# A change to a kernel

A Trainium2 kernel in raw Bass. Each change is traced through the code before it is run; then its result is given, and at the end why.

## The inputs

From the reference program:

~~~python
D_MODEL = 1024
BATCH = 1
SEQ = 512
DEPTH = 2
N_A = DEPTH // 2
N_B = DEPTH - N_A
N_VRES = max(N_A - 1, 0)
HEAD_DIM = 64
N_HEADS = D_MODEL // HEAD_DIM
D_FF = 4 * D_MODEL
DECAY_LORA = 64
AAA_LORA = 64
MV_LORA = 32
GATE_LORA = 160
Q_BLOCK = 128
N_MOD = 6
NORM_EPS = 1e-6
GN_EPS = 64e-5
L2_EPS = 1e-12
CTX_LEN = 256
GRID_W = 64
N_MIXERS = 2
EXPAND = 2
D_INNER = EXPAND * D_MODEL
MLSTM_HEADS = 4
MLSTM_HEAD_DIM = D_INNER // MLSTM_HEADS
CHUNK = 64
CONV_K = 3
FOURIER_GROUPS = 8
FOURIER_GROUP_DIM = D_INNER // FOURIER_GROUPS
N_MLSTM_LAYERS = (DEPTH + 1) // 2
N_FOURIER_LAYERS = DEPTH // 2
LAST_MLSTM = ((DEPTH - 1) // N_MIXERS) * N_MIXERS
EPS = 1e-6
H = MLSTM_HEADS
DH = MLSTM_HEAD_DIM
_drawn_inputs = setup_inputs
def setup_inputs(seed=0):
    out = dict(first_inputs(seed))
    for name, value in second_inputs(seed + 1).items():
        if name != "x":
            out[name + "_2"] = value
    return out
def setup_inputs(seed=0):
    import zlib
    import numpy as np
    out = dict(_drawn_inputs(seed))
    spreads = {}
    factors = {'rw_w1': 8.0,
     'rw_w2': 8.0,
     'rw_kk': 3.925,
     'rw_ka': 3.745,
     'rw_lnw': 4.175,
     'rw_lnb': 6.234,
     'kv_norm_g': 8.0,
     'kv_mod_b': 8.0,
     'kv_kg': 8.0,
     'fx_qg': 8.0,
     'm_conv_b_2': 2.97,
     'm_b_i_2': 8.0}
    for name, (base, spread) in spreads.items():
        noise = np.random.default_rng([zlib.crc32(name.encode()), seed]).standard_normal(out[name].shape)
        drawn = base * np.exp(spread * noise) if base else spread * noise
        out[name] = __import__('jax').numpy.asarray(drawn.astype(out[name].dtype))
    for name, factor in factors.items():
        out[name] = (out[name] * factor).astype(out[name].dtype)
    return out
~~~

## The kernel

This version passes the check below. Parts that the changes do not touch are left out, as marked.

~~~python
from contextlib import ExitStack
import numpy as np
import concourse.bass as bass
from concourse import mybir
F32 = mybir.dt.float32
F32R = mybir.dt.float32r
ACT = mybir.ActivationFunctionType
ALU = mybir.AluOpType
AX = mybir.AxisListType
ds = bass.ds
P = 128
T = 512
D = 1024
KT = D // P
# ... lines 15 to 18 left out
ET = E2 // P
CH = 64
NC = T // CH
BLK = 2048
# ... lines 23 to 29 stand in the diff
def cols(v):
    return np.ascontiguousarray(np.asarray(v).reshape(-1, P).T)
def blocks(w, width=256, kt=8):
    w = np.asarray(w)
# ... lines 34 to 43 left out
def stream(x):
    def mlp(i):
        up, down = x["mlp_up"][i], x["mlp_down"][i]
# ... lines 47 to 82 left out
    for h in range(4):
        c, after = slice(512 * h, 512 * (h + 1)), slice(512 * (h + 1), 512 * (h + 2))
        gate = np.zeros((1, P, 12, P), wif.dtype)
        for t in range(3):
            for d in range(2):
                part = wif[d, t, c].reshape(4, P, 8).transpose(1, 0, 2)
# ... lines 89 to 105 left out
def vectors(x):
# ... lines 107 to 118 left out
    pair = [cols(x[n][0]) for n in ("rw_kk", "rw_ka", "rw_rk", "rw_lnw", "rw_lnb")]
# ... lines 120 to 126 left out
    bias = np.zeros((P, 1), np.float32)
# ... lines 128 to 134 left out
def constants():
# ... lines 136 to 141 left out
    up, upi = same * (i[:, None] < i[None]), same * (i[:, None] <= i[None])
# ... lines 143 to 145 left out
    c["keep"] = np.tile(np.arange(T) % CH != 0, (P, 1))
# ... lines 147 to 160 left out
def layout(x):
    seq = stream(x)
    vec, con = vectors(x), constants()
# ... lines 164 to 173 left out
    vat, cat = {}, {}
    for table, parts in ((vat, vec), (cat, con)):
        at = 0
# ... lines 177 to 186 left out
class Engine:
    def __init__(self, book, name):
        self.book, self.name, self.latest = book, name, None
        self.made, self.took = {}, {}
    def up(self, sem):
        self.made[sem] = self.made.get(sem, 0) + 1
        self.latest = sem
        return sem, 1
# ... lines 195 to 202 left out
    def last(self):
        return self.latest, self.book.base.get(self.latest, 0) + self.made[self.latest]
    def need(self, sem, k=1):
        self.took[sem] = self.took.get(sem, 0) + k
        return sem, self.book.base.get(sem, 0) + self.took[sem]
    def again(self, sem):
        n = self.took.get(sem, 0)
        self.took[sem] = n + 1
        if isinstance(n, int) and n == 0:
            return []
        return [(sem, self.book.base.get(sem, 0) + n)]
    def loop(self, e, n, body):
        made, took, latest = dict(self.made), dict(self.took), self.latest
        body(Dry(), 0)
        dm = {s: v - made.get(s, 0) for s, v in self.made.items()}
        dt = {s: v - took.get(s, 0) for s, v in self.took.items()}
        def at(start, step, i):
            return {s: start.get(s, 0) + (i * step[s] if step[s] else 0) for s in step}
        self.latest = latest
        with e.Fori(0, n) as i:
            self.made, self.took = at(made, dm, i), at(took, dt, i)
            body(e, i)
        self.made, self.took = at(made, dm, n), at(took, dt, n)
class Book:
    def __init__(self, nc, ctx):
        self.nc, self.ctx, self.base, self.sems = nc, ctx, {}, {}
        self.engines = [Engine(self, n) for n in ("pe", "act", "dve", "pool", "sp")]
    def sem(self, name):
        if name not in self.sems:
            self.sems[name] = self.ctx.enter_context(self.nc.semaphore(name))
        return self.sems[name]
# ... lines 234 to 238 left out
def program(nc, A, out, plan, vat, cat, stop=None):
    ctx = ExitStack()
    with ctx:
        book = Book(nc, ctx)
        PE, AC, VE, GP, SP = book.engines
        sem = book.sem
        def fixed(name, shape, dt=F32):
            return ctx.enter_context(nc.sbuf_tensor(name, shape, dt))
# ... lines 247 to 253 left out
        vec = fixed("vec_sb", [P, A["vec"].shape[1]])
# ... lines 255 to 268 left out
        def tiles(name, at, n=None, dt=F32, shape=None):
            shape = shape or [P, n, T]
            words = int(np.prod(shape[1:]))
            assert at * T + words <= NT * T, (name, at, words, NT)
            if name not in named:
                named[name] = nc.alloc_sbuf_tensor_at(name, shape, dt, offset=off0 + at * 2048)
            return named[name]
        ps = ctx.enter_context(nc.psum_tensor("ps", [P, 8, 512], F32))
# ... lines 277 to 279 left out
        def C(name):
            at, width = cat[name]
            return con[:, at:at + width]
        ident, ones, head = C("ident"), C("ones"), C("head")
# ... lines 284 to 299 left out
        def settle(e):
            e.nop(nofuse=True)
# ... lines 302 to 365 left out
        acc_free = [sem(f"acc_free{b}") for b in range(NACC)]
# ... lines 367 to 425 left out
        def norm_pe(e, bank_no, n=T):
            e.wait_ge(*PE.need(sem("square_added"), KT - 1))
            e.matmul(ps[:, bank_no, :n], ones, rms[:, 1, :n], start=True, stop=True).then_inc(*PE.up(sem("square_sum")))
        def norm_act(e, src, bank_no, shift=None, n=T, hi=None):
# ... lines 430 to 434 left out
            e.activation(rms[:, 0, :n], ps[:, bank_no, :n], ACT.Sqrt, bias=C("epsn"),
                         scale=1.0 / D).then_inc(*AC.up(sem("rms")))
            if hi is not None:
                for k in range(KT):
                    e.wait_ge(*AC.need(sem("scaled")))
                    e.activation(hi(k), nt[:, k % 2, :n], ACT.Identity,
                                 bias=shift(k)).then_inc(*AC.up(sem("rounded")))
        def norm_dve(e, src, gain, shift=None, n=T, hi=None, lo=None, plain=None):
# ... lines 443 to 507 left out
                sp.dma_start(vec[:], A["vec"]).then_inc(*SP.up16(sem("vec_loaded")))
# ... lines 509 to 553 left out
        w_sb, a_sb, r_sb, k_sb, v_sb = (tiles(n, 33 + 8 * j, KT) for j, n in enumerate(
# ... lines 555 to 558 left out
        with nc.Block() as block:
# ... lines 560 to 583 left out
            def _(dve):
# ... lines 585 to 598 left out
                def hidden_low(x, lo, hi):
                    dve.wait_ge(*VE.need(sem("hid_high")))
                    dve.tensor_tensor(lo, x, hi.bitcast(F32), ALU.subtract).then_inc(*VE.up(sem("hid_ready")))
# ... lines 602 to 605 left out
                for n in range(2):
                    rr = slice(64 * n, 64 * n + 64)
# ... lines 608 to 613 left out
            def _(act):
                def high(buf, tiles_=range(KT)):
                    for k in tiles_:
                        act.wait_ge(*AC.need(sem("mixed")))
                        act.activation(buf[0][:, k], mix[:, k % 2], ACT.Copy).then_inc(*AC.up(sem("mix_high")))
                def read_out(dst, func, bias=0.0, rows=slice(0, P)):
                    b = bank()
                    act.wait_ge(*AC.need(acc_ready))
                    act.activation(dst, ps[rows, b], func, bias=bias).then_inc(*AC.up(acc_free[b]))
                def hidden(x, func, hi, rows=slice(0, P)):
                    read_out(x, func, rows=rows)
                    act.wait_ge(*AC.last())
                    act.activation(hi, x, ACT.Copy).then_inc(*AC.up(sem("hid_high")))
# ... lines 627 to 630 left out
                for n, func in enumerate((ACT.Tanh, ACT.Copy)):
                    rr = slice(64 * n, 64 * n + 64)
                    hidden(hid[rr, 0], func, hidh[rr, 0], rr)
                high(A_)
                for to, buf in ((k_sb, B_), (v_sb, A_)):
                    for k in range(KT):
# ... lines 637 to 639 left out
                        else:
                            read_out(to[:, k], ACT.Copy)
                            high(buf, (k,))
                for k in range(KT):
                    read_out(w_sb[:, k], ACT.Sigmoid, V("w0", k))
                for k in range(KT):
                    read_out(a_sb[:, k], ACT.Sigmoid, V("a0", k))
                for n in range(2):
# ... lines 648 to 659 stand in the diff
        xav = work("xav", 2, [P, 4, 2, P])
# ... lines 661 to 681 stand in the diff
            return buf[:, ds(i, 1)].rearrange("p a t -> p (a t)")
        def chunks(ap):
            return ap.rearrange("p (c t) -> p c t", t=CH)
        with nc.Block() as block:
# ... lines 686 to 717 left out
            def _(pe):
                n_act, n_dve = WKV_ACT, WKV_DVE
                def turn_of(e, i, conditions=COND_TURN):
                    ready, last, made = {}, {}, {"a": 0, "v": 0}
                    seen, wanted = {"a": 0, "v": 0}, []
                    def wait_for_wanted():
                        for to, s, tot in (("a", ev_a, n_act), ("v", ev_v, n_dve)):
                            latest = max([n for t, n in wanted if t == to] + [0])
                            if latest > seen[to]:
                                e.wait_ge(s, book.base.get(s, 0) + i * tot + latest)
                                seen[to] = latest
                        wanted.clear()
                    if not isinstance(i, int) or i:
                        e.wait_ge(ev_a, book.base.get(ev_a, 0) + i * n_act)
                        e.wait_ge(ev_v, book.base.get(ev_v, 0) + i * n_dve)
                    def unit(name, to, products, n=256, transpose=False):
                        b = wkv_bank[name]
                        if b in last:
                            wanted.append(last[b])
                        wait_for_wanted()
                        o = products(b)
                        made[to] += 1
                        ready[name] = last[b] = (to, made[to])
                        o.then_inc(*PE.up(to_act if to == "a" else to_dve))
# ... lines 742 to 761 left out
                    taken = [0]
                    def cond_block():
                        if taken[0] == conditions:
                            return
                        k = taken[0]
                        taken[0] += 1
                        e.wait_ge(*PE.need(sem("cond_summed")))
                        for j in range(2):
# ... lines 770 to 785 stand in the diff
                            return vs[:, c].rearrange("p a t -> p (a t)")
                        G = range(2)
                        for g in G:
                            mats("GB", "v", g, 512, (m(bb), arw))
                        for g in G:
                            mats("GA", "v", g, 256, (m(ar, 0), m(bb)))
                        for g in G:
                            turned("BT", "a", g, m(bb))
# ... lines 794 to 845 left out
                        yb = wkv_bank["Y", half]
# ... lines 847 to 851 left out
                        for c in range(4):
# ... lines 853 to 859 left out
                            unit(("S", half, c), "v", state)
                            yc = ps[:, yb, c * P:(c + 1) * P]
                            e.matmul(yc, fg[:, c, 1], abrb[:, c, 1], start=True, stop=False)
                            e.matmul(yc, vt[:, c], akrk[:, c, 1], start=False, stop=False)
                            o = e.matmul(yc, old, adt[:, c], start=False, stop=True)
# ... lines 865 to 891 stand in the diff
                                "p a t -> p (a t)")), ACT.Copy)
                        o.then_inc(*AC.up(sem("v_twice")))
                        for name, to in (("BT", bt), ("AT", xav), ("KT", kt), ("A2", a2), ("A2T", a2t), ("AV", xav),
                                         ("A4", ad), ("A4T", adt), ("A8", a2), ("TD", a2t), ("M", ad), ("MT", adt),
                                         ("M2", a2), ("FG", fg)):
                            for g in range(2):
                                cc = slice(2 * g, 2 * g + 2)
                                n = 512 if name == "FG" else 256
                                if name == "FG":
                                    dst = to[:, cc].rearrange("p c a t -> p (c a t)")
                                elif name == "AT":
                                    dst = to[:, cc, 0]
                                elif name == "AV":
                                    dst = to[:, cc, 1]
                                else:
                                    dst = to[:, cc].rearrange("p c t -> p (c t)")
                                src = ps[:, b[name, half, g], :n]
                                if name in ("AT", "AV"):
# ... lines 910 to 968 stand in the diff
                            return ps[:, b[name, half, g], :n]
                        def bc(z, k, n):
                            return z.rearrange("p (a n) -> p a n", a=1).broadcast_to([P, k, n])
                        def add(name, g, to, other):
                            e.wait_ge(*VE.need(to_dve))
                            taken(e.tensor_tensor(to[:, cc(g)], src(name, g).rearrange("p (c t) -> p c t", c=2),
                                                  other, ALU.add))
                        def masked(name, g, to, mask):
                            e.wait_ge(*VE.need(to_dve))
                            return e.tensor_tensor(to, src(name, g).rearrange("p (c t) -> p c t", c=2), mask, ALU.mult)
                        for g in range(2):
                            e.wait_ge(*VE.need(to_dve))
# ... lines 981 to 988 left out
                        for g in range(2):
                            e.wait_ge(*VE.need(to_dve))
# ... lines 991 to 993 left out
                        for g in range(2):
                            taken(masked("VT", g, vt[:, cc(g)], bc(head, 2, P)))
                        for name in ("P2", "P3", "P4", "Q", "T"):
                            for g in range(2):
                                add(name, g, pt, pt[:, cc(g)])
                        for g in range(2):
                            add("PHI", g, ad, bc(ident, 2, P))
                        for g in range(2):
# ... lines 1002 to 1020 stand in the diff
            n = [c for _, m, c in plan if m == name][0]
            lo, hi = part[0], part[1] or n
            q = firsts[name][1] + lo
            if hi - lo <= 2:
                for j in range(hi - lo):
                    block_of(e, q + j, 0, xhi, xlo, nk, width, **kw)
# ... lines 1027 to 1033 left out
        def add_to_x(e, gate, n=KT):
            def four(f, i):
                for j in range(4):
# ... lines 1037 to 1039 left out
                    f.scalar_tensor_tensor(xt, ps[:, b], gate(4 * i + j), xt, ALU.mult,
                                           ALU.add).then_inc(*VE.up(acc_free[b]))
# ... lines 1042 to 1044 left out
        with nc.Block() as block:
# ... lines 1046 to 1058 left out
            def _(act):
                for k in range(KT):
                    act.wait_ge(*AC.need(acc_free[k % NACC]))
                    act.activation(hh[:, k], yg[:, k % 2], ACT.Copy).then_inc(*AC.up(sem("rounded")))
                act.dma_start(x_sb[:], A["xT"]).then_inc(*AC.up16(sem("x_again")))
            @block.vector
            def _(dve):
# ... lines 1066 to 1076 left out
                chain = sem("dve")
# ... lines 1078 to 1130 left out
                            pe.wait_ge(*PE.need(sem("mid_ready"), KT))
# ... lines 1132 to 1147 left out
                                for w in AC.again(sem("mid_ready")):
# ... lines 1149 to 1168 left out
                                                ALU.subtract).then_inc(*VE.up(sem("mid_ready")))
# ... lines 1170 to 1181 left out
        with nc.Block() as block:
# ... lines 1183 to 1211 left out
            def _(dve):
                VE.skip(acc_ready, KT + 1)
                chain = sem("dve")
# ... lines 1215 to 1257 left out
        with nc.Block() as block:
            @block.tensor
            def _(pe):
# ... lines 1261 to 1263 left out
                def two_heads(e, i):
                    for j in range(2):
# ... lines 1266 to 1269 left out
                        o.then_inc(*PE.up(sem("qk_sum")))
# ... lines 1271 to 1282 left out
            def _(act):
                def two_heads(e, i):
                    for j, src in enumerate((q_sb, kk_sb)):
                        e.wait_ge(sem("qk_sum"), book.base[sem("qk_sum")] + 2 * i + j - 1)
                        settle(e)
                        e.activation(qk_sq[:, j], one_of(src, i), ACT.Square).then_inc(*AC.up(sem("qk_squared")))
                AC.loop(act, KT, two_heads)
                act.wait_ge(sem("qk_sum"), book.base[sem("qk_sum")] + 2 * KT)
                act.activation(qk_rms[:], ps[:, 5:7, :64], ACT.Sqrt, bias=C("epsn"),
                               scale=1.0 / 64).then_inc(*AC.up(sem("qk_rms")))
                for h in range(16):
                    act.wait_ge(*AC.need(acc_ready))
                    act.activation(fall[:, h], ps[:, h % 4], ACT.Copy).then_inc(*AC.up(acc_free[h % 4]))
                act.wait_ge(*AC.need(sem("qk_rows"), 2))
                act.activation(rows[:], ps[:16, 5:7], ACT.Copy).then_inc(*AC.up(sem("rows_ready")))
            @block.vector
            def _(dve):
# ... lines 1300 to 1302 left out
                dve.reciprocal(qk_rms[:], qk_rms[:]).then_inc(*VE.up(sem("qk_inverse")))
        qn, kn = tiles("qn", 24, shape=[P, T]), tiles("kn", 25, shape=[P, T])
        vp = tiles("vp", 28, shape=[P, 4, P])
        otile = tiles("otile", 29, shape=[P, T])
        sc, pr = tiles("sc", 64, 4), tiles("pr", 68, 2)
        ptr = tiles("ptr", 70, 4)
        oh, ol = tiles("oh", 48, KT, F32R), tiles("ol", 32, KT, F32R)
# ... lines 1310 to 1316 stand in the diff
        phase_start()
        scored, read, turned_read = sem("scores"), sem("scores_read"), sem("turned_read")
        with nc.Block() as block:
            @block.tensor
            def _(pe):
                def prepare(e):
                    e.wait_ge(*PE.need(sem("pair_ready")))
# ... lines 1324 to 1327 left out
                def scores(e, i, n, free=None):
                    h, t = items[n]
                    rr = slice(64 * h, 64 * h + 64)
                    if free is not None:
                        e.wait_ge(read, book.base.get(read, 0) + NI * i + free + 1)
                    e.matmul(ps[:, score_bank[n], :P * (t + 1)], qn[rr, P * t:P * t + P], kn[rr, :P * (t + 1)],
                             start=True, stop=True).then_inc(*PE.up(scored))
                def turned(e, i, n):
                    h, t = items[n]
                    e.wait_ge(*PE.need(sem("p_ready")))
                    if n >= 2:
                        e.wait_ge(turned_read, book.base.get(turned_read, 0) + NI * i + n - 1)
# ... lines 1340 to 1342 left out
                def values(e, i, h):
                    rr = slice(64 * h, 64 * h + 64)
                    if h == 0:
                        e.wait_ge(*PE.need(sem("v_copied")))
                        e.wait_ge(sem("o_gated"), book.base.get(sem("o_gated"), 0) + 2 * i)
                    e.wait_ge(turned_read, book.base.get(turned_read, 0) + NI * i + 4 * h + 4)
# ... lines 1349 to 1351 left out
                def turn_of(e, i, more=True):
                    scores(e, i, 2)
                    for n in range(NI):
                        if n + 3 < NI:
                            scores(e, i, n + 3, n)
                        elif more and n == 5:
                            prepare(e)
                        elif more:
                            scores(e, i, n - 6, n)
                        if n == 4:
                            values(e, i, 0)
                        turned(e, i, n)
                    values(e, i, 1)
# ... lines 1365 to 1370 left out
            def _(act):
                def select(e, i):
                    for h in range(2):
                        src = ident[:16, ds(2 * i + h, 1)] if not isinstance(i, int) else ident[:16, 2 * i + h:2 * i + h + 1]
                        o = e.activation(pair_sel[:, 64 * h:64 * h + 64], src.broadcast_to([16, 64]), ACT.Copy)
                    o.then_inc(*AC.up(sem("pair_ready")))
                def exp(e, n):
# ... lines 1378 to 1382 left out
                def turn_of(e, i, more=True):
                    for n, (h, t) in enumerate(items):
                        if n + 1 < NI:
                            exp(e, n + 1)
                        elif more:
                            exp(e, 0)
                        e.wait_ge(*AC.need(sem("p_turned")))
                        e.activation(ptr[:, 0:t + 1, P * t:P * t + P], ps[:, 4 + n % 2, :P * (t + 1)].rearrange(
                            "p (s t) -> p s t", t=P), ACT.Copy).then_inc(*AC.up(turned_read))
                        if n == 0:
                            e.activation(vp[:], vtok[:, :, ds(i * P, P)], ACT.Copy).then_inc(*AC.up(sem("v_copied")))
                        if n == 1 and more:
                            select(e, i + 1)
# ... lines 1396 to 1400 left out
            def _(dve):
                chain = sem("dve")
                dve.tensor_scalar(qgs[:], V("qg", 0), 0.125, None, ALU.mult).then_inc(*VE.up(chain))
                dve.wait_ge(*VE.last())
                def step(e, o, s=chain):
                    o.then_inc(*VE.up(s))
                    e.wait_ge(*VE.last())
# ... lines 1408 to 1430 left out
                def gate(e, i, h):
                    rr = slice(64 * h, 64 * h + 64)
                    e.wait_ge(*VE.need(sem("o_done")))
                    step(e, e.tensor_tensor(otile[rr], ps[rr, 6], one_of(g_sb, i)[rr], ALU.mult), sem("o_gated"))
                def turn_of(e, i, more=True):
                    for n in range(NI):
                        divide(e, n)
                        if n + 2 < NI:
                            softmax(e, i, n + 2)
                        elif more:
                            softmax(e, i + 1, n - 6)
                        if n == 5 and more:
                            prepare(e, i + 1)
                        if n == 5:
                            gate(e, i, 0)
                    gate(e, i, 1)
                    step(e, e.tensor_copy(one_of(oh, i), otile[:]))
                    step(e, e.tensor_tensor(one_of(ol, i), otile[:], one_of(oh, i).bitcast(F32), ALU.subtract))
# ... lines 1449 to 1492 left out
        for src, gain_no, shift, part, n in ((x_sb, 5, ada0[:, 0, 0:8], LAT, T), (ctx_sb, 6, ada0[:, 1, 0:8],
                                                                                   slice(0, TX), TX)):
# ... lines 1495 to 1515 left out
        HM = 4
# ... lines 1517 to 1538 left out
            def taken(what, h, n):
                return acc_taken, book.base.get(acc_taken, 0) + place[what, h, n] + 1
# ... lines 1541 to 1694 left out
                def step(o, s=None):
                    o.then_inc(*VE.up(s or sem("dve")))
                    dve.wait_ge(*VE.last())
# ... lines 1698 to 1755 left out
                def spread(i, n):
                    if n == 0 and i >= 2:
                        pe.wait_ge(*PE.need(sem("h_dev")))
                    if n >= 2 or (i == 1 and n == 0):
                        pe.wait_ge(*PE.need(sem("spread_taken"), 1 if n else 2))
                    rr = slice(32 * (n // 2), 32 * (n // 2) + 4)
                    one = ident[rr, 32 * (n // 2) + i:32 * (n // 2) + i + 1].broadcast_to([4, P])
                    pe.matmul(ps[:, 6 + n % 2], one, nrow[rr, n % 2], start=True, stop=True).then_inc(*PE.up(sem("spread")))
# ... lines 1764 to 1810 left out
                    act.wait_ge(*AC.need(sem("spread")))
# ... lines 1812 to 1868 left out
                def step(o, s=None):
                    o.then_inc(*VE.up(s or sem("dve")))
                    dve.wait_ge(*VE.last())
# ... lines 1872 to 2123 left out
def kernel(**inputs):
# ... lines 2125 to 2127 left out
    arrays, plan, vat, cat = layout(x)
    nc = bacc.Bacc("TRN2", target_bir_lowering=False, num_devices=1)
    A = {n: nc.dram_tensor(n, a.shape, F32, kind="ExternalInput").ap() for n, a in arrays.items()}
# ... lines 2131 to 2135 left out
~~~

## The check

Each version is built for the chip and then run in the instruction-level simulator with its race detector on. The run must end, and the outputs must be finite and agree with the reference within bounds. A version can fail by a data race, a semaphore race, a deadlock, NaN or inf, wrong values, a read of memory that it has not written, or a refusal by the build. The simulator fills memory that was never written with NaN and refuses most reads of bytes that still belong to an earlier tile.

## Change 1, to the kernel above

~~~diff
--- before.py
+++ after.py
@@ -23,7 +23,9 @@
 RAW, SPL = 2, 2
 COND_TURN = 12
 NACC = 4
-LAGGED = (*(f"acc_free{b}" for b in range(NACC)), "mat_by_act", "mat_by_dve", "mid_ready", "qk_sum", "qk_sum",
+LAGGED = (*(f"{n}{j}" for n in ("kk_squared", "kk_summed", "scale_used", "centred", "bonus_used", "y_summed")
+            for j in range(2)), "scale_spread",
+          *(f"acc_free{b}" for b in range(NACC)), "mat_by_act", "mat_by_dve", "mid_ready", "qk_sum", "qk_sum",
           "o_gated", "gt_used0", "gt_used1", "gt_used2", "gt_used3")
 HALF = 0.6065306597126334
 NORM_EPS, GN_EPS = 1e-6, 64e-5
@@ -648,12 +650,11 @@
                     hidden(hidg[:, n], ACT.Sigmoid, sgh[:, n])
         if stop == "proj":
             return finish_debug([w_sb, a_sb, r_sb, k_sb, v_sb])
-        w = iter([0, 1, 2, 3] + list(range(8, 33)))
+        w = iter(range(8, 33))
         def work(name, n=1, shape=None):
             at = [next(w) for _ in range(n)]
             assert at[-1] - at[0] == n - 1
             return tiles(name, at[0], n, shape=shape or [P, 4, P])
-        t1, t2, t3, t4 = (work(f"t{j}", shape=[P, T]) for j in range(1, 5))
         ar = work("ar", 2, [P, 4, 2, P])
         abrb = work("abrb", 2, [P, 4, 2, P])
         akrk = work("akrk", 2, [P, 4, 2, P])
@@ -661,21 +662,26 @@
         fg = work("fg", 2, [P, 4, 2, P])
         bb, kb, bt, kt, vt, ad, adt, aot, pt, a2, a2t = (work(n) for n in (
             "bb", "kb", "bt", "kt", "vt", "ad", "adt", "aot", "pt", "a2", "a2t"))
-        kkn, wc, yt = (work(n, shape=[P, T]) for n in ("kkn", "wc", "yt"))
         st = work("st", shape=[P, 2, P])
-        pv = fixed("pv", [P, 5])
+        wend = fixed("wend", [P, NC * KT])
+        pair_sel = fixed("pair_sel", [16, P])
+        (kraw, ksq, cum, prev), (ep, en, e3, kkn) = ([tiles(n, at + 2 * j, 2) for j, n in enumerate(names_)]
+                                                     for at, names_ in ((10, ("kraw", "ksq", "cum", "prev")),
+                                                                        (20, ("ep", "en", "e3", "kkn"))))
+        gain = tiles("gain", 0, 2)
+        inv, inv_row = tiles("inv", 2, shape=[P, 64]), tiles("inv_row", 3, shape=[16, T])
+        tb, ysq, zb = (tiles(n, 10 + 2 * j, 2) for j, n in enumerate(("tb", "ysq", "zb")))
         to_act, to_dve, ev_a, ev_v = sem("mat_for_act"), sem("mat_for_dve"), sem("mat_by_act"), sem("mat_by_dve")
         vs = tiles("vs", 73, shape=[P, 4, 2, CH])
         WKV_STEPS = ("GB", "GA", "BT", "GK", "AT", "KT", "VT", "A2", "A2T", "AV", "P2", "A4", "A4T", "P3", "A8", "P4",
                      "TD", "M", "MT", "Q", "M2", "T", "FG", "PHI", "E")
         WKV_DVE_STEPS = ("GB", "GA", "GK", "VT", "P2", "P3", "P4", "Q", "T", "PHI", "E")
-        WKV_ACT = 2 * (2 * (len(WKV_STEPS) - len(WKV_DVE_STEPS)) + 1) + 2
-        WKV_DVE = 2 * (2 * len(WKV_DVE_STEPS) + 4) + 2
-        wkv_order = ["norm", "bonus"]
+        WKV_ACT = 2 * (2 * (len(WKV_STEPS) - len(WKV_DVE_STEPS)) + 1)
+        WKV_DVE = 2 * (2 * len(WKV_DVE_STEPS) + 4)
+        wkv_order = []
         for half in range(2):
             wkv_order += [(n, half, g) for n in WKV_STEPS for g in range(2)] + [("Y", half)]
             wkv_order += [("S", half, c) for c in range(4)]
-        wkv_order += ["mean", "var"]
         wkv_bank = {n: j % 7 for j, n in enumerate(wkv_order)}
         phase_start()
         def tile_of(buf, i):
@@ -770,16 +776,11 @@
                             o = e.matmul(ps[:, 7, ds(i * 2 * COND_TURN + 2 * k + j, 1)], csum[:, k, j * P:(j + 1) * P],
                                          ones[:, 0:1], start=True, stop=True)
                         o.then_inc(*PE.up(sem("cond_taken")))
-                    def headsum(name, to, src):
-                        unit(name, to, lambda b: e.matmul(ps[:, b], head, src[:], start=True, stop=True))
-                    e.wait_ge(*PE.need(sem("kk_squared")))
-                    headsum("norm", "a", t1)
-                    e.wait_ge(*PE.need(sem("rk_ready")))
-                    headsum("bonus", "v", t2)
                     def m(buf, part=None):
                         return (lambda c: buf[:, c]) if part is None else (lambda c: buf[:, c, part])
                     for half in range(2):
                         e.wait_ge(*PE.need(sem("bd_ready")))
+                        e.wait_ge(*PE.need(sem("kb_ready")))
                         def arw(c):
                             return ar[:, c].rearrange("p a t -> p (a t)")
                         def vdup(c):
@@ -865,27 +866,60 @@
                         o.then_inc(*PE.up(to_act))
                         made["a"] += 1
                         last[yb] = ("a", made["a"])
-                    wanted.append(last[yb])
-                    headsum("mean", "v", yt)
-                    e.wait_ge(*PE.need(sem("y_squared")))
-                    headsum("var", "a", t1)
                     assert made == {"a": n_act, "v": n_dve}, made
+                def head_squares(e, i, j, src, bank_no, s):
+                    for t in range(4):
+                        o = e.matmul(ps[:, bank_no, ds(2 * (2 * i + j) + 16 * t, 2)], src[:, j, P * t:P * t + P],
+                                     head[:, 0:P:64], start=True, stop=True)
+                    o.then_inc(*PE.up(s))
+                def inverse_rows():
+                    pe.wait_ge(*PE.need(sem("inverse")))
+                    for t in range(4):
+                        o = pe.transpose(ps[:16, 6, P * t:P * t + P], inv[:, 16 * t:16 * t + 16], ident)
+                    o.then_inc(*PE.up(sem("rows_turned")))
+                def spread(e, j):
+                    e.wait_ge(*PE.need(sem("pair_ready")))
+                    for w_ in PE.again(sem(f"scale_used{j}")):
+                        e.wait_ge(*w_)
+                    e.matmul(ps[:, j], pair_sel[:], inv_row[:], start=True, stop=True).then_inc(*PE.up(sem("scale_spread")))
+                def kk_sums(e, i):
+                    for j in range(2):
+                        e.wait_ge(*PE.need(sem(f"kk_squared{j}")))
+                        head_squares(e, i, j, ksq, 5, sem(f"kk_summed{j}"))
+                PE.loop(pe, KT // 2, kk_sums)
+                inverse_rows()
+                PE.loop(pe, KT // 2, lambda e, i: (spread(e, 0), spread(e, 1)))
                 PE.loop(pe, KT - 1, turn_of)
                 turn_of(pe, KT - 1, conditions=0)
+                pe.wait_ge(ev_a, book.base.get(ev_a, 0) + KT * WKV_ACT)
+                pe.wait_ge(ev_v, book.base.get(ev_v, 0) + KT * WKV_DVE)
+                def y_sums(e, i):
+                    for j in range(2):
+                        for w_ in PE.again(sem(f"centred{j}")):
+                            e.wait_ge(*w_)
+                        e.matmul(ps[:, j], head, tile_of(w_sb, 2 * i + j), start=True,
+                                 stop=True).then_inc(*PE.up(sem("mean_ready")))
+                    for j in range(2):
+                        e.wait_ge(*PE.need(sem("rk_ready")))
+                        for w_ in PE.again(sem(f"bonus_used{j}")):
+                            e.wait_ge(*w_)
+                        e.matmul(ps[:, 2 + j], head, tb[:, j], start=True, stop=True).then_inc(*PE.up(sem("bonus_ready")))
+                    for j in range(2):
+                        e.wait_ge(*PE.need(sem("y_squared")))
+                        head_squares(e, i, j, ysq, 5, sem(f"y_summed{j}"))
+                PE.loop(pe, KT // 2, y_sums)
+                inverse_rows()
+                PE.loop(pe, KT // 2, lambda e, i: (spread(e, 0), spread(e, 1)))
             @block.scalar
             def _(act):
-                def copy(e, to, bank_no, n=256, func=ACT.Copy, own=ev_a, **kw):
-                    e.wait_ge(*AC.need(to_act))
-                    e.activation(to, ps[:, bank_no, :n], func, **kw).then_inc(*AC.up(own))
-                def turn_of(e, i):
+                def diagonal_k(e, i, half):
+                    for h in range(2):
+                        rr = slice(64 * h, 64 * h + 64)
+                        settle(e)
+                        o = e.activation(kb[rr, :, rr], chunks(tile_of(k_sb, i)[rr, 256 * half:256 * half + 256]), ACT.Copy)
+                    o.then_inc(*AC.up(sem("kb_ready")))
+                def turn_of(e, i, more=True):
                     b = wkv_bank
-                    e.wait_ge(*AC.need(sem("kr_ready")))
-                    e.activation(t1[:], kkn[:], ACT.Square).then_inc(*AC.up(sem("kk_squared")))
-                    copy(e, t1[:], b["norm"], T, ACT.Sqrt)
-                    e.wait_ge(*AC.need(sem("cum_ready")))
-                    e.activation(wc[:], t4[:], ACT.Exp).then_inc(*AC.up(sem("exp")))
-                    e.activation(t4[:], t4[:], ACT.Exp, scale=-1.0).then_inc(*AC.up(sem("exp")))
-                    e.activation(t3[:], t3[:], ACT.Exp).then_inc(*AC.up(sem("exp")))
                     for half in range(2):
                         for a in range(2):
                             o = e.activation(vs[:, :, a], chunks(v_sb[:, ds(i, 1), half * 256:half * 256 + 256].rearrange(
@@ -910,59 +944,130 @@
                                     src = src.rearrange("p (c t) -> p c t", c=2)
                                 e.wait_ge(*AC.need(to_act))
                                 e.activation(dst, src, ACT.Copy).then_inc(*AC.up(ev_a))
+                        if half == 0 or more:
+                            diagonal_k(e, i + half, 1 - half)
                         e.wait_ge(*AC.need(to_act))
+                        settle(e)
                         for h in range(2):
-                            o = e.activation(chunks(yt[64 * h:64 * h + 64, half * 256:(half + 1) * 256]),
+                            o = e.activation(chunks(tile_of(w_sb, i)[64 * h:64 * h + 64, half * 256:(half + 1) * 256]),
                                              ps[64 * h:64 * h + 64, b["Y", half]].rearrange(
                                                  "p (c t) -> p c t", c=4)[:, :, 64 * h:64 * h + 64], ACT.Copy)
                         o.then_inc(*AC.up(ev_a))
-                    e.wait_ge(ev_v, book.base.get(ev_v, 0) + i * WKV_DVE + WKV_DVE)
-                    e.activation(t1[:], yt[:], ACT.Square).then_inc(*AC.up(sem("y_squared")))
-                    copy(e, t2[:], b["var"], T, ACT.Sqrt, bias=C("epsg"), scale=1.0 / 64)
-                AC.loop(act, KT, turn_of)
+                def select(e, i, j):
+                    e.wait_ge(sem("scale_spread"), book.base[sem("scale_spread")] + uses[0] + 2 * i + j)
+                    settle(e)
+                    for h in range(2):
+                        o = e.activation(pair_sel[:, 64 * h:64 * h + 64],
+                                         ident[:16, ds(4 * i + 2 * j + h, 1)].broadcast_to([16, 64]), ACT.Copy)
+                    o.then_inc(*AC.up(sem("pair_ready")))
+                def inverse_rows(s, eps):
+                    act.wait_ge(*s)
+                    act.activation(inv[:], ps[:, 5, :64], ACT.Sqrt, **eps).then_inc(*AC.up(sem("norms")))
+                    act.wait_ge(*AC.need(sem("rows_turned")))
+                    act.activation(inv_row[:], ps[:16, 6], ACT.Copy).then_inc(*AC.up(sem("none")))
+                    act.wait_ge(*AC.last())
+                def all_of(s):
+                    return s, book.base.get(s, 0) + KT // 2
+                uses = [0]
+                def kk_squares(e, i):
+                    for j in range(2):
+                        e.wait_ge(*AC.need(sem("kk_raw")))
+                        for w_ in AC.again(sem(f"kk_summed{j}")):
+                            e.wait_ge(*w_)
+                        e.activation(ksq[:, j], kraw[:, j], ACT.Square).then_inc(*AC.up(sem(f"kk_squared{j}")))
+                AC.loop(act, KT // 2, kk_squares)
+                act.wait_ge(*all_of(sem("kk_summed0")))
+                inverse_rows(all_of(sem("kk_summed1")), {})
+                def factors(e, i):
+                    for j in range(2):
+                        select(e, i, j)
+                        e.wait_ge(*AC.need(sem("cum_ready")))
+                        for to, src, f in ((ep, cum, -HALF), (en, cum, HALF), (e3, prev, -HALF)):
+                            e.activation(to[:, j], src[:, j], ACT.Exp, scale=f).then_inc(*AC.up(sem("exp")))
+                AC.loop(act, KT // 2, factors)
+                act.wait_ge(*AC.need(sem("diagonals_clear")))
+                diagonal_k(act, 0, 0)
+                AC.loop(act, KT - 1, turn_of)
+                turn_of(act, KT - 1, more=False)
+                def y_squares(e, i):
+                    for j in range(2):
+                        e.wait_ge(*AC.need(sem(f"centred{j}")))
+                        for w_ in AC.again(sem(f"y_summed{j}")):
+                            e.wait_ge(*w_)
+                        settle(e)
+                        e.activation(ysq[:, j], tile_of(w_sb, 2 * i + j), ACT.Square).then_inc(*AC.up(sem("y_squared")))
+                AC.loop(act, KT // 2, y_squares)
+                act.wait_ge(*all_of(sem("y_summed0")))
+                inverse_rows(all_of(sem("y_summed1")), {"bias": C("epsg"), "scale": 1.0 / 64})
+                uses[0] = KT
+                AC.loop(act, KT // 2, lambda e, i: (select(e, i, 0), select(e, i, 1)))
             @block.vector
             def _(dve):
                 chain = sem("dve")
-                for buf in (ar[:], bb[:], kb[:]):
-                    dve.memset(buf, 0.0).then_inc(*VE.up(chain))
-                def turn_of(e, i):
+                at = vat["pair"][0]
+                def pv(i, n):
+                    return vec[:, ds(i * 5 + at + n, 1)]
+                def own(e):
+                    e.wait_ge(*VE.last())
+                def inverse(eps):
+                    dve.wait_ge(*VE.need(sem("norms")))
+                    if eps:
+                        dve.tensor_scalar(inv[:], inv[:], 1e-12, None, ALU.max).then_inc(*VE.up(chain))
+                        dve.wait_ge(*VE.last())
+                    dve.reciprocal(inv[:], inv[:]).then_inc(*VE.up(sem("inverse")))
+                def kk_raw(e, i):
+                    for j in range(2):
+                        for w_ in VE.again(sem(f"kk_squared{j}")):
+                            e.wait_ge(*w_)
+                        e.tensor_scalar(kraw[:, j], tile_of(k_sb, 2 * i + j), pv(2 * i + j, 0), None,
+                                        ALU.mult).then_inc(*VE.up(sem("kk_raw")))
+                VE.loop(dve, KT // 2, kk_raw)
+                inverse(True)
+                def products(e, i):
+                    for j in range(2):
+                        wx = tile_of(w_sb, 2 * i + j)
+                        e.tensor_tensor_scan(cum[:, j], C("keep"), wx, 0.0, ALU.mult, ALU.add).then_inc(*VE.up(chain))
+                        own(e)
+                        e.tensor_tensor(prev[:, j], cum[:, j], wx, ALU.subtract).then_inc(*VE.up(sem("cum_ready")))
+                    for j in range(2):
+                        g = 2 * i + j
+                        kx, rx, wx, ax = (tile_of(z, g) for z in (k_sb, r_sb, w_sb, a_sb))
+                        e.wait_ge(*VE.need(sem("scale_spread")))
+                        e.scalar_tensor_tensor(kkn[:, j], kx, pv(g, 0), ps[:, j], ALU.mult,
+                                               ALU.mult).then_inc(*VE.up(sem(f"scale_used{j}")))
+                        e.tensor_scalar(gain[:, j], ax, -1.0, pv(g, 1), ALU.add, ALU.mult).then_inc(*VE.up(chain))
+                        own(e)
+                        e.scalar_tensor_tensor(kx, gain[:, j], 1.0, kx, ALU.add, ALU.mult).then_inc(*VE.up(chain))
+                        e.tensor_tensor(ax, kkn[:, j], ax, ALU.mult).then_inc(*VE.up(chain))
+                        e.wait_ge(*VE.need(sem("exp"), 3))
+                        e.tensor_copy(wend[:, ds(NC * g, NC)], ep[:, j, CH - 1::CH]).then_inc(*VE.up(chain))
+                        e.scalar_tensor_tensor(wx, kkn[:, j], -1.0, e3[:, j], ALU.mult, ALU.mult).then_inc(*VE.up(chain))
+                        e.tensor_tensor(rx, rx, ep[:, j], ALU.mult).then_inc(*VE.up(chain))
+                        own(e)
+                        e.tensor_tensor(ax, ax, en[:, j], ALU.mult).then_inc(*VE.up(chain))
+                        e.tensor_tensor(kx, kx, en[:, j], ALU.mult).then_inc(*VE.up(chain))
+                        own(e)
+                VE.loop(dve, KT // 2, products)
+                for buf in (ar, bb, kb):
+                    dve.memset(buf[:], 0.0).then_inc(*VE.up(sem("diagonals_clear") if buf is kb else chain))
+                dve.wait_ge(*VE.last())
+                def diagonal(e, i, half, n):
+                    h, what = n % 2, n // 2
+                    rr = slice(64 * h, 64 * h + 64)
+                    src = chunks(tile_of((w_sb, r_sb, a_sb)[what], i)[rr, 256 * half:256 * half + 256])
+                    dst = bb[rr, :, rr] if what == 2 else ar[rr, :, what, rr]
+                    e.tensor_copy(dst, src).then_inc(*VE.up(sem("bd_ready") if n == 5 else chain))
+                for n in range(6):
+                    diagonal(dve, 0, 0, n)
+                def turn_of(e, i, more=True):
                     b = wkv_bank
-                    kx, rx, vx, wx, ax = (tile_of(z, i) for z in (k_sb, r_sb, v_sb, w_sb, a_sb))
                     def step(o, s=chain):
                         o.then_inc(*VE.up(s))
                         e.wait_ge(*VE.last())
                     def taken(o):
                         o.then_inc(*VE.up(ev_v))
-                    at = vat["pair"][0]
-                    step(e.tensor_copy(pv[:], vec[:, ds(i * 5 + at, 5)]))
                     e.memset(st[:, 0], 0.0).then_inc(*VE.up(chain))
-                    e.tensor_scalar(kkn[:], kx, pv[:, 0:1], None, ALU.mult).then_inc(*VE.up(sem("kr_ready")))
-                    e.tensor_scalar(t3[:], wx, -HALF, None, ALU.mult).then_inc(*VE.up(chain))
-                    step(e.tensor_scalar(t2[:], ax, -1.0, pv[:, 1:2], ALU.add, ALU.mult))
-                    e.tensor_tensor_scan(t4[:], C("keep"), t3[:], 0.0, ALU.mult, ALU.add).then_inc(*VE.up(chain))
-                    step(e.scalar_tensor_tensor(kx, t2[:], 1.0, kx, ALU.add, ALU.mult))
-                    e.tensor_tensor(t3[:], t4[:], t3[:], ALU.subtract).then_inc(*VE.up(sem("cum_ready")))
-                    e.scalar_tensor_tensor(t2[:], rx, pv[:, 2:3], kx, ALU.mult,
-                                           ALU.mult).then_inc(*VE.up(sem("rk_ready")))
-                    e.wait_ge(ev_a, book.base.get(ev_a, 0) + i * WKV_ACT + 1)
-                    step(e.tensor_scalar(t1[:], t1[:], 1e-12, None, ALU.max))
-                    step(e.reciprocal(t1[:], t1[:]))
-                    step(e.tensor_tensor(kkn[:], kkn[:], t1[:], ALU.mult))
-                    step(e.tensor_tensor(ax, kkn[:], ax, ALU.mult))
-                    e.wait_ge(*VE.need(to_dve))
-                    taken(e.tensor_tensor(wx, ps[:, b["bonus"]], vx, ALU.mult))
-                    e.wait_ge(*VE.need(sem("exp"), 3))
                     for half in range(2):
-                        for h in range(2):
-                            rr, tc = slice(64 * h, 64 * h + 64), slice(256 * half, 256 * half + 256)
-                            def part(z):
-                                return chunks(z[rr, tc])
-                            e.scalar_tensor_tensor(ar[rr, :, 0, rr], part(kkn[:]), -1.0, part(t3[:]), ALU.mult,
-                                                   ALU.mult)
-                            e.tensor_tensor(ar[rr, :, 1, rr], part(rx), part(wc[:]), ALU.mult)
-                            e.tensor_tensor(bb[rr, :, rr], part(ax), part(t4[:]), ALU.mult)
-                            o = e.tensor_tensor(kb[rr, :, rr], part(kx), part(t4[:]), ALU.mult)
-                        o.then_inc(*VE.up(sem("bd_ready")))
                         def cc(g):
                             return slice(2 * g, 2 * g + 2)
                         def src(name, g, n=256):
@@ -1002,19 +1107,45 @@
                             add("E", g, adt, ar[:, cc(g), 1])
                         for c in range(4):
                             e.wait_ge(*VE.need(to_dve))
-                            tl = (4 * half + c) * CH + CH - 1
-                            taken(e.tensor_scalar(st[:, (c + 1) % 2], ps[:, b["S", half, c], :P], wc[:, tl:tl + 1],
-                                                  None, ALU.mult))
-                    e.wait_ge(*VE.need(to_dve))
-                    e.scalar_tensor_tensor(yt[:], ps[:, b["mean"]], -1.0 / 64, yt[:], ALU.mult,
-                                           ALU.add).then_inc(*VE.up(ev_v))
-                    e.wait_ge(*VE.last())
-                    e.wait_ge(ev_a, book.base.get(ev_a, 0) + i * WKV_ACT + WKV_ACT)
-                    step(e.reciprocal(t2[:], t2[:]))
-                    step(e.tensor_tensor(yt[:], yt[:], t2[:], ALU.mult))
-                    step(e.tensor_scalar(yt[:], yt[:], pv[:, 3:4], pv[:, 4:5], ALU.mult, ALU.add))
-                    step(e.tensor_tensor(rx, yt[:], wx, ALU.add))
-                VE.loop(dve, KT, turn_of)
+                            taken(e.tensor_scalar(st[:, (c + 1) % 2], ps[:, b["S", half, c], :P],
+                                                  wend[:, ds(NC * i + 4 * half + c, 1)], None, ALU.mult))
+                            if c < 3 and (half == 0 or more):
+                                diagonal(e, i + half, 1 - half, 2 * c)
+                                diagonal(e, i + half, 1 - half, 2 * c + 1)
+                        own(e)
+                VE.loop(dve, KT - 1, turn_of)
+                turn_of(dve, KT - 1, more=False)
+                def centre(e, i):
+                    for j in range(2):
+                        rx, kx = (tile_of(z, 2 * i + j) for z in (r_sb, k_sb))
+                        e.scalar_tensor_tensor(tb[:, j], rx, pv(2 * i + j, 2), kx, ALU.mult,
+                                               ALU.mult).then_inc(*VE.up(sem("rk_ready")))
+                    for j in range(2):
+                        yx = tile_of(w_sb, 2 * i + j)
+                        e.wait_ge(*VE.need(sem("mean_ready")))
+                        e.scalar_tensor_tensor(yx, ps[:, j], -1.0 / 64, yx, ALU.mult,
+                                               ALU.add).then_inc(*VE.up(sem(f"centred{j}")))
+                    for j in range(2):
+                        vx = tile_of(v_sb, 2 * i + j)
+                        e.wait_ge(*VE.need(sem("bonus_ready")))
+                        e.tensor_tensor(vx, ps[:, 2 + j], vx, ALU.mult).then_inc(*VE.up(sem(f"bonus_used{j}")))
+                VE.loop(dve, KT // 2, centre)
+                inverse(False)
+                def finish(e, i):
+                    for j in range(2):
+                        e.wait_ge(*VE.need(sem("scale_spread")))
+                        e.tensor_tensor(zb[:, j], tile_of(w_sb, 2 * i + j), ps[:, j],
+                                        ALU.mult).then_inc(*VE.up(sem(f"scale_used{j}")))
+                    own(e)
+                    for j in range(2):
+                        e.tensor_scalar(zb[:, j], zb[:, j], pv(2 * i + j, 3), pv(2 * i + j, 4), ALU.mult,
+                                        ALU.add).then_inc(*VE.up(chain))
+                    own(e)
+                    for j in range(2):
+                        e.tensor_tensor(tile_of(r_sb, 2 * i + j), zb[:, j], tile_of(v_sb, 2 * i + j),
+                                        ALU.add).then_inc(*VE.up(chain))
+                    own(e)
+                VE.loop(dve, KT // 2, finish)
         if stop == "wkv":
             return finish_debug([r_sb])
         def linear(e, name, xhi, xlo, part=(0, None), nk=8, width=256, **kw):
@@ -1310,7 +1441,6 @@
         sm = fixed("sm", [P, 4, 3])
         qgs = fixed("qgs", [P, 1])
         ftp = fixed("ftp", [P, 4, 2])
-        pair_sel = fixed("pair_sel", [16, P])
         items = [(h, t) for h in range(2) for t in range(4)]
         NI = len(items)
         score_bank = [0, 1, 2, 0, 1, 2, 0, 1]
~~~

### Trace

1. Hunks in order.
   - `LAGGED` gains six pairs of semaphore names and `scale_spread`.
   - The work list becomes slots 8 to 32. `t1`..`t4`, `wc`, `yt` and `pv` go. `wend` and an earlier `pair_sel` arrive, with overlays at slots 0-3, 10-17 and 20-27.
   - `WKV_ACT`, `WKV_DVE` and `wkv_order` lose the norm, bonus, mean and var steps.
   - PE drops `headsum`, waits on `kb_ready`, and gets `kk_sums`, `inverse_rows`, `spread` and `y_sums` around the turns (banks 0-3, 5, 6).
   - ACT gets `diagonal_k`, `select`, squares, factors and Y copies into `w_sb`.
   - DVE gets `kk_raw`, `products`, `diagonal`, `centre` and `finish`.
   - The later `pair_sel` allocation goes.

2. Slots: `ar` 8-9, `abrb` 10-11, `akrk` 12-13, `xav` 14-15, `fg` 16-17, `bb` 18, `kb` 19, `bt` 20, `kt` 21, `vt` 22, `ad` 23, `adt` 24, `aot` 25, `pt` 26, `a2` 27, `a2t` 28, `st` 29. The overlays are `kraw` 10-11, `ksq` 12-13, `cum` 14-15, `prev` 16-17, `ep` 20-21, `en` 22-23, `e3` 24-25, `kkn` 26-27. Later come `tb` 10-11, `ysq` 12-13 and `zb` 14-15. The memsets of `ar`, `bb` and `kb` touch 8-9, 18 and 19, clear of the first overlays. Every overlay needs an order against the work buffer of the same slot, at entry and at exit of the turns.

3. Counts. There are 25 steps, 11 of them on DVE and 14 on ACT. ACT: 2*(2*14+1) = 58. DVE: 2*(2*11+4) = 52. The removed units are one ACT pair and one DVE pair, matching the dropped `+ 2`. `wkv_order` has 55 entries per half, so bank distances are unchanged and all banks shift by two. In half 0, `Y` is index 50, bank 1, and `S` takes banks 2 to 5. In half 1, `Y` is index 105, bank 0, and `S` takes 1 to 4. No clash.

4. `kk_sums`: do ring slots get overwritten early? `kraw[:, j]` on trip i waits through `VE.again(kk_squared{j})` for base+i. `ksq[:, j]` waits on `kk_summed{j}` likewise. Trip 0 asks for base, trip 3 asks for base+3. `all_of` asks for base+4, and four trips make four increments per j. `head_squares` writes columns 16t+2(2i+j) of bank 5; the largest is 48+14, two wide, so exactly 64 columns. Each matmul is a single start/stop group, and `first_mm` clears bits, not data, so earlier columns survive. Closed.

5. Inverse rows: transposing 16 columns per t places head 2g+h on row 2g+h and token 128t onward on columns. `select` picks `ident[:16, 4i+2j+h]`, the same head. `pair_sel` is rewritten only after `scale_spread` reaches base+2i+j, i.e. all previous spreads; in the second use `uses[0]` is KT = 8, equal to the first eight spreads. `inv_row` is completed by `act.wait_ge(*AC.last())` before any `select`, so `pair_ready` covers it.

6. `products`: `cum` is the scan of the raw decay and the factor -HALF moves into the `Exp` scale, so `ep`, `en` and `e3` are the former exponentials. DVE waits for three `exp` counts before reading `ep[:, j]`. ACT refills `ep` on the next trip only after the next `cum_ready`, which DVE issues after the closing `own(e)`. `gain`, `kx` and `ax` each have an `own(e)` between writer and reader. `scalar_tensor_tensor(kkn[:, j], kx, ..., ps[:, j])` has one PSUM tensor, which is legal. The bonus later uses r·ep times k·en, whose exponentials cancel. Values agree.

7. Diagonals: `bd_ready` rises once before the turns, twice in each of seven turns and once in the last: 16, against 16 PE waits. `kb_ready` counts the same: 16. `kb` is rewritten by ACT after it has waited for the FG products, which follow GK and KT on PE, whose matmuls complete in program order. `bb` and `ar` are rewritten after S products, later than GB, GA and BT. The E add reading `ar` is on DVE itself; PE waits for its `ev_v` before the S products. Entry into the turns: the first ACT copy into `bt` follows `bd_ready`, hence follows the last `ep` read. Closed.

8. Exit from the turns, half 1, on PE: `unit(("S", half, c), "v", state)` comes first. Then come the Y matmuls `e.matmul(yc, fg[:, c, 1], abrb[:, c, 1], ...)`, `vt[:, c], akrk[:, c, 1]` and `old, adt[:, c]`. For c = 3 the Y matmuls are issued after the S product that increments `to_dve`. Their own signal, `o.then_inc(*PE.up(to_act))`, goes to ACT.

9. DVE on the same stretch: for c = 3 it waits `VE.need(to_dve)`, does the `st` scaling, skips `diagonal` since `c < 3` fails, and does `own(e)`, a wait only on its own `ev_v`. `turn_of(dve, KT - 1, more=False)` then returns and `VE.loop(dve, KT // 2, centre)` starts.

10. The first instructions of `centre` are `e.scalar_tensor_tensor(tb[:, j], rx, pv(2 * i + j, 2), kx, ...)` with no wait ahead of them. The first wait, `mean_ready`, stands after both j. Does something order the write of `tb` after the Y matmuls? `tb` is `tiles("tb", 10, 2)`: `tb[:, 0]` is slot 10, `tb[:, 1]` slot 11. `abrb` has 1024 words per partition: c = 0, 1 in slot 10 and c = 2, 3 in slot 11. So `tb[:, 1]` overwrites `abrb[:, 3, 1]`, words 896 to 1023, while PE's read for Y c = 3 is known to DVE only as issued after the S product.

11. Candidate closers. `tb[:, 0]` is safe: the c = 0 and c = 1 Y matmuls precede the S product of c = 3 in program order. For `tb[:, 1]`, the PE waits `pe.wait_ge(ev_a, ... KT * WKV_ACT)` and its `ev_v` partner hold PE, not DVE. `rk_ready` goes from DVE to PE. The removed DVE code waited for the mean product, issued after all Y matmuls, and that wait left with it. Earlier turns are covered because the next `abrb` write follows a later `to_dve`; the last turn has no such wait. Nothing printed orders this pair. The overview page of the Trainium skill says engines synchronise only through semaphores and that unsynchronised access to the same memory is a real hazard.

12. Remaining places. `ysq` (slots 12-13) waits `centred`, which follows `mean_ready`, so it is after all Y reads. `zb` is later still. `w_sb` in `centre` is read after `mean_ready`, and PE waited for all `ev_a` first. In `y_sums`, banks 0-1 are guarded by `centred`, banks 2-3 by `bonus_used`, and the second `spread` by `inverse` and `scale_used`. `wend` adds 256 bytes while `pv` leaves; growth is small. `phase_start` is left out, so how `LAGGED` biases values is not printed; every new lagged wait has its name listed.

13. Weighing: one fault stands, the DVE write of `tb[:, 1]` against the PE read of `abrb[:, 3, 1]` in the last turn. In time, PE may well finish before DVE gets past the scaling and `tb[:, 0]`, so values could come out right. The missing order is nevertheless present on every schedule. The forecast is a reported data race, with a pass only if detection depends on real overlap.

Verdict before the run: it fails with a data race (chance of passing: 14 in 100).

### Result

The version failed with a data race.

~~~text
RaceCondition: Single-core race (core 0)
WRITE(tb_1694) without proper synchronization with prior op READ(abrb_1667) which is PE instruction #3043, but this WRITE is only synchronized with PE instructions through #3042.
Prior Instruction I-3751 :  PE Matmult out=[dt.float32@ps_set+384:[[4096, 128], [1, 128]]] in=[dt.float32@abrb_1667_set+896:[[1024, 128], [1, 128]], dt.float32@fg_1670_set+896:[[1024, 128], [1, 128]]] start_tensor_calc=True stop_tensor_calc=False tile_size=(128, 128) tile_position=(0, 0) 
Current Instruction I-5204 : DVE TensorScalarPtr out=[dt.float32@tb_1694_set+512:[[1024, 128], [1, 512]]] in=[dt.float32@r_sb_339_set:R[DVE_tmp_5211][[4096, 128], [1, 512]], dt.float32@vec_sb_set:R[DVE_tmp_5219][[564, 128], [1, 1]], dt.float32@k_sb_340_set:R[DVE_tmp_5221][[4096, 128], [1, 512]]] op0=AluOpType.mult reverse0=False op1=AluOpType.mult reverse1=False apply_transpose=False is_tensor_scalar_addr=False is_scalar_tensor_tensor=True is_tensor_tensor_scan=False negate_second_output=False  update:S[rk_ready]++1
~~~

## Trying a fix

Steps 10 and 11 found this fault. The write at `tb` +512 is `tb[:, 1]`; I-3751, PE #3043, reads `abrb` +896 for bank 0, column 384. DVE is synchronised only through #3042; it needs a wait covering the last Y product.

~~~diff
--- before.py
+++ after.py
@@ -1130,4 +1130,5 @@
                         e.wait_ge(*VE.need(sem("bonus_ready")))
                         e.tensor_tensor(vx, ps[:, 2 + j], vx, ALU.mult).then_inc(*VE.up(sem(f"bonus_used{j}")))
+                dve.wait_ge(ev_a, book.base.get(ev_a, 0) + KT * WKV_ACT)
                 VE.loop(dve, KT // 2, centre)
                 inverse(False)
~~~

The final `ev_a` count comes from ACT after it waits for the last `to_act`, which PE raises after every Y matmul. DVE then reaches `centre` after all reads of `abrb`. The target matches PE's own wait; no later increment exists in these loops, and ACT's last turn needs nothing from `centre`, so no deadlock follows. The `finish` reads follow `norms` or `own`. A further fault in the overlays or left-out lines remains the main risk. Chance of passing: 82 in 100.

The patched version passed the check.

The run confirms that the final `ev_a` count orders both `tb` writes after the last Y reads; the patched version was not run on a chip. This cures the fault and keeps the whole change. It orders slightly more than the reads need: `tb[:, 0]` waits too, and both wait for ACT's Y copy, so that overlap is given up. Placing `tb` at slots 30 and 31, past `st`, is another place to mend.

## Why change 1 failed

The deciding rule comes from the overview page of the Trainium skill: engines are ordered only through semaphores. Before the change `t2`, which held this product, had slot 1 to itself, so its write shared no bytes with `abrb`.

On a chip the hazard is real, but DVE must first scale `st` and issue `tb[:, 0]`, so the read likely finishes in time; actual corruption is unsettled (not run).

The trace in hindsight. The forecast of a data race was right. Steps 8 to 11 decided it and hold: the S signal precedes the last Y matmuls, `own(e)` waits only on DVE's own count, and nothing holds DVE before `tb[:, 1]`. Bank 0 for the last Y, computed in step 3, fits the message.

Recounted: 58 and 52 units, 16 `bd_ready`, 16 `kb_ready`, 64 columns, 256 bytes for `wend`.

The pass of the patched version supports the closures of steps 4 to 7 and 12 in the simulator only. The added wait also stands before the writes of `ysq` and `zb`, so the pass does not test alone what step 12 says of them. Step 7 rested partly on the left-out product lines for which matmuls read `kb`, `bb` and `ar`; step 12 left `phase_start` open. The trace named no second fault, and the run showed none.

To carry over. When new scratch tiles are overlaid on a loop's work buffers, check at the last trip that the first write to them is ordered, directly or through other engines, after every other engine's final read of those bytes, especially if a removed block carried that wait.
